# Scalar-engine wait for the transfer-added weight tiles of product P7 in the last feed-forward down projection

A Trainium2 kernel in raw Bass, reviewed for correctness before it was run.

## The reference

~~~python
import jax, jax.numpy as jnp
from jax import lax
import numpy as np
D_MODEL = 1024
BATCH = 1
SEQ = 512
DEPTH = 2
N_MIXERS = 2
N_GLA = (DEPTH + 1) // 2
N_POOL = DEPTH // 2
EPS = 1e-6
D_FF = 2816
GLA_HEADS = 4
GLA_KD = D_MODEL // 2
GLA_VD = D_MODEL
GLA_DK = GLA_KD // GLA_HEADS
GLA_DV = GLA_VD // GLA_HEADS
GATE_RANK = 16
GATE_TAU = 16.0
CHUNK = 64
POOL_WINDOWS = (2, 4, 8, 16)
POOL_GROUPS = len(POOL_WINDOWS)
POOL_GC = D_MODEL // POOL_GROUPS
MEM_LEN = 256
X_HEADS = 4
X_DH = D_MODEL // X_HEADS
kernel_name = "hybrid_gla_pool_macaron_memxattn"
def rmsnorm(x, g):
    xf = x.astype(jnp.float32)
    y = xf * lax.rsqrt(jnp.mean(xf * xf, axis=-1, keepdims=True) + EPS)
    return (y * g.astype(jnp.float32)).astype(x.dtype)
def swiglu_ffn(h, w_gu, w_down):
    g, u = jnp.split(h @ w_gu, 2, axis=-1)
    return (jax.nn.silu(g) * u) @ w_down
def gla_mixer(h, w_in, w_g1, w_g2, b_g, g_onorm, w_out):
    B, S, _ = h.shape
    N = S // CHUNK
    f32 = jnp.float32
    proj = h @ w_in
    q, k, v, r = jnp.split(proj, [GLA_KD, 2 * GLA_KD, 2 * GLA_KD + GLA_VD], axis=-1)
    glog = jax.nn.log_sigmoid(((h @ w_g1) @ w_g2 + b_g).astype(f32)) / GATE_TAU
    def heads(t, dh):
        return t.reshape(B, N, CHUNK, GLA_HEADS, dh).transpose(0, 3, 1, 2, 4).astype(f32)
    q = heads(q, GLA_DK) * (GLA_DK ** -0.5)
    k = heads(k, GLA_DK)
    v = heads(v, GLA_DV)
    b = jnp.cumsum(heads(glog, GLA_DK), axis=3)
    b_last = b[:, :, :, -1:, :]
    b_ref = b[:, :, :, CHUNK // 2 - 1:CHUNK // 2, :]
    A = jnp.einsum('bhnik,bhnjk->bhnij', q * jnp.exp(b - b_ref), k * jnp.exp(b_ref - b))
    causal = jnp.tril(jnp.ones((CHUNK, CHUNK), dtype=bool))
    A = jnp.where(causal, A, 0.0)
    o_intra = jnp.einsum('bhnij,bhnjv->bhniv', A, v)
    q_in = q * jnp.exp(b)
    k_st = k * jnp.exp(b_last - b)
    decay = jnp.exp(b_last[:, :, :, 0, :])
    def step(state, xs):
        qn, kn, vn, dn = xs
        o = jnp.einsum('bhik,bhkv->bhiv', qn, state)
        state = dn[..., None] * state + jnp.einsum('bhjk,bhjv->bhkv', kn, vn)
        return state, o
    xs = tuple(jnp.moveaxis(t, 2, 0) for t in (q_in, k_st, v, decay))
    s0 = jnp.zeros((B, GLA_HEADS, GLA_DK, GLA_DV), f32)
    _, o_inter = lax.scan(step, s0, xs)
    o = o_intra + jnp.moveaxis(o_inter, 0, 2)
    o = o.transpose(0, 2, 3, 1, 4).reshape(B, S, GLA_HEADS, GLA_DV)
    o = rmsnorm(o, g_onorm).reshape(B, S, GLA_VD)
    o = (o * jax.nn.silu(r.astype(f32))).astype(h.dtype)
    return o @ w_out
def causal_window_mean(u, w):
    S = u.shape[1]
    cs = jnp.cumsum(u.astype(jnp.float32), axis=1)
    cs = jnp.pad(cs, ((0, 0), (1, 0), (0, 0)))
    upper = cs[:, 1:]
    lower = jnp.pad(cs, ((0, 0), (w - 1, 0), (0, 0)))[:, :S]
    count = jnp.minimum(jnp.arange(1, S + 1), w).astype(jnp.float32)
    return (upper - lower) / count[None, :, None]
def pool_mixer(h, w_grp, b_grp, scale):
    B, S, _ = h.shape
    groups = []
    for gi, w in enumerate(POOL_WINDOWS):
        u = h[..., gi * POOL_GC:(gi + 1) * POOL_GC]
        groups.append(causal_window_mean(u, w) - u.astype(jnp.float32))
    p = jnp.stack(groups, axis=2).astype(h.dtype)
    y = jnp.einsum('bsgc,gcd->bsgd', p, w_grp) + b_grp
    return y.reshape(B, S, D_MODEL) * scale
def mem_cross_attn(h, mem_n, w_q, w_kv, w_o):
    B, S, _ = h.shape
    q = (h @ w_q).reshape(B, S, X_HEADS, X_DH)
    k, v = jnp.split(mem_n @ w_kv, 2, axis=-1)
    k = k.reshape(B, MEM_LEN, X_HEADS, X_DH)
    v = v.reshape(B, MEM_LEN, X_HEADS, X_DH)
    s = jnp.einsum('bshd,bmhd->bhsm', q, k).astype(jnp.float32) * (X_DH ** -0.5)
    p = jax.nn.softmax(s, axis=-1).astype(h.dtype)
    o = jnp.einsum('bhsm,bmhd->bshd', p, v).reshape(B, S, D_MODEL)
    return o @ w_o
def setup_inputs(seed: int = 0) -> dict:
    key = jax.random.key(seed)
    ks = iter(jax.random.split(key, 40))
    def nrm(shape, fan_in):
        return jax.random.normal(next(ks), shape, jnp.float32) * (fan_in ** -0.5)
    def gain(shape):
        return 1.0 + 0.02 * jax.random.normal(next(ks), shape, jnp.float32)
    def small(shape):
        return 0.01 * jax.random.normal(next(ks), shape, jnp.float32)
    D = D_MODEL
    return {
        "x": jax.random.normal(next(ks), (BATCH, SEQ, D), jnp.float32),
        "mem": jax.random.normal(next(ks), (BATCH, MEM_LEN, D), jnp.float32),
        "n_ffn1": gain((DEPTH, D)),
        "ffn1_w_gu": nrm((DEPTH, D, 2 * D_FF), D),
        "ffn1_w_down": nrm((DEPTH, D_FF, D), D_FF),
        "n_mix": gain((DEPTH, D)),
        "gla_w_in": nrm((N_GLA, D, 2 * GLA_KD + 2 * GLA_VD), D),
        "gla_w_g1": nrm((N_GLA, D, GATE_RANK), D),
        "gla_w_g2": nrm((N_GLA, GATE_RANK, GLA_KD), GATE_RANK),
        "gla_b_g": small((N_GLA, GLA_KD)),
        "gla_onorm": gain((N_GLA, GLA_DV)),
        "gla_w_out": nrm((N_GLA, GLA_VD, D), GLA_VD),
        "pool_w": nrm((N_POOL, POOL_GROUPS, POOL_GC, POOL_GC), POOL_GC),
        "pool_b": small((N_POOL, POOL_GROUPS, POOL_GC)),
        "pool_scale": gain((N_POOL, D)),
        "n_xattn": gain((DEPTH, D)),
        "n_mem": gain((DEPTH, D)),
        "x_w_q": nrm((DEPTH, D, D), D),
        "x_w_kv": nrm((DEPTH, D, 2 * D), D),
        "x_w_o": nrm((DEPTH, D, D), D),
        "n_ffn2": gain((DEPTH, D)),
        "ffn2_w_gu": nrm((DEPTH, D, 2 * D_FF), D),
        "ffn2_w_down": nrm((DEPTH, D_FF, D), D_FF),
        "n_final": gain((D,)),
    }
def reference(x, mem, n_ffn1, ffn1_w_gu, ffn1_w_down, n_mix, gla_w_in, gla_w_g1,
              gla_w_g2, gla_b_g, gla_onorm, gla_w_out, pool_w, pool_b, pool_scale,
              n_xattn, n_mem, x_w_q, x_w_kv, x_w_o, n_ffn2, ffn2_w_gu, ffn2_w_down,
              n_final):
    for i in range(DEPTH):
        x = x + 0.5 * swiglu_ffn(rmsnorm(x, n_ffn1[i]), ffn1_w_gu[i], ffn1_w_down[i])
        h = rmsnorm(x, n_mix[i])
        j = i // N_MIXERS
        if i % N_MIXERS == 0:
            mix = gla_mixer(h, gla_w_in[j], gla_w_g1[j], gla_w_g2[j], gla_b_g[j],
                            gla_onorm[j], gla_w_out[j])
        else:
            mix = pool_mixer(h, pool_w[j], pool_b[j], pool_scale[j])
        x = x + mix
        x = x + mem_cross_attn(rmsnorm(x, n_xattn[i]), rmsnorm(mem, n_mem[i]),
                               x_w_q[i], x_w_kv[i], x_w_o[i])
        x = x + 0.5 * swiglu_ffn(rmsnorm(x, n_ffn2[i]), ffn2_w_gu[i], ffn2_w_down[i])
    return rmsnorm(x, n_final)
_drawn_inputs = setup_inputs
def setup_inputs(seed=0):
    import zlib
    import numpy as np
    out = dict(_drawn_inputs(seed))
    spreads = {}
    factors = {'n_ffn1': 4.032,
     'gla_b_g': 8.0,
     'gla_onorm': 5.109,
     'pool_b': 8.0,
     'pool_scale': 19.359,
     'n_xattn': 8.0,
     'n_mem': 8.0,
     'n_ffn2': 6.351,
     'n_final': 8.442}
    for name, (base, spread) in spreads.items():
        noise = np.random.default_rng([zlib.crc32(name.encode()), seed]).standard_normal(out[name].shape)
        drawn = base * np.exp(spread * noise) if base else spread * noise
        out[name] = __import__('jax').numpy.asarray(drawn.astype(out[name].dtype))
    for name, factor in factors.items():
        out[name] = (out[name] * factor).astype(out[name].dtype)
    return out
~~~

## The kernel before

This version failed with a data race:

~~~text
RaceCondition: Single-core race (core 0)
READ(raw) without proper synchronization with prior op WRITE(raw) that updates mem_loaded to 64, but this READ only waited on mem_loaded >= 48. The prior op is SDMA packets on SWDGE queue 0 (qPoolDynamic) engines 0,1,2,3,4,5,6,7,8,9,10,11,12,13,14,15 (#294 on engine 0).
Prior Instruction I-1776 :  PL DMACopy wait:S[w_lo_ready]>=267 out=[dt.float32@raw_set+3072:[[4096, 128], [512, 2], [1, 512]]] in=[dt.float32@in_ffn2_w_down_set+3146240:[[1024, 128], [131072, 2], [1, 512]]] queue=qPoolDynamic mode=Copy oob_is_err=True cce_op=AluOpType.add single_packet=False ant_dge_precooked=False  update:S[mem_loaded]+=16
Current Instruction I-14881 : ACT Activation wait:S[part_done]>=432 out=[dt.float32r@w_hi_set+1024:[[4096, 128], [1, 1024]]] in=[dt.float32@raw_set+3072:[[4096, 128], [1, 1024]], 0, 1, 0] func=ActivationFunctionType.Copy  update:S[w_hi_ready]++1
~~~

Parts that the change does not touch are left out, as marked.

~~~python
from collections import namedtuple
from contextlib import ExitStack
import concourse.bass as bass
from concourse import mybir
F32 = mybir.dt.float32
F32R = mybir.dt.float32r
I32 = mybir.dt.int32
ALU = mybir.AluOpType
ACT = mybir.ActivationFunctionType
AX_X = mybir.AxisListType.X
P = 128
KB = 1024
def trunk(nc, io, out):
    _, SEQ, D = io.x.shape
    MEM = io.mem.shape[1]
    D_FF = io.ffn1_w_down.shape[1]
    T = SEQ // P
    C = D // P
    FC = D_FF // P
    HEADS = 4
    DK = D // 2 // HEADS
    DV = D // HEADS
    RANK = io.gla_w_g1.shape[2]
    TAU = 16.0
    CH = 64
    DH = D // HEADS
    MT = MEM // P
    EPS = 1e-6
    WINDOWS = (2, 4, 8, 16)
    PAD = WINDOWS[-1]
    RUNS = (1, 1, 2, 1)
    COLS = 256
    assert (SEQ, D, DK, DV, MT, FC) == (512, 1024, P, 2 * P, 2, 22)
    FEEDS = (0, 3, 4, 7)
    HALF = FC // 2
    HALF_GROUPS = ((0, 6), (6, 5))
    KH, TH = C // 2, SEQ // 2
    PLAIN_FIRST = (4, 2, 2, 2)
    PRODUCTS = 7
    P1, P5, P6, P4, P2, P7, P3 = range(PRODUCTS)
    SPOT = {P1: 0, P5: 1, P6: 2, P2: 3, P7: 4, P3: 5, P4: 7}
    SUM_OF = {P5: 0, P7: 1, P6: 2, P4: 3}
    SUM_STEP = {P5: 1, P7: 1, P6: 2, P4: 3}
    X_SUM_OF = {P5: 0, P6: 1, P7: 2, P3: 3}
    LEADING = (P1, P5, P6, P2)
    X_BACK = (11, 13, 15, 17)
    DOWN_ORDER = (P1, P2, P5, P6, P3, P7, P4)
    DOWN_GROUPS = ((0, 4), (4, 4), (8, 3))
    DOWN_TILES = ((0, 2), (2, 2), (4, 2), (6, 2), (8, 2), (10, 1))
    PER = len(DOWN_TILES)
    LAST_TILE = PER * PRODUCTS
    BY_BLOCK = LAST_TILE - 4
    POSTS = {P1: ((0, 0, 1), (1, 0, 1)), P2: ((0, 0, -1), (1, 0, -1)), P5: ((2, 1, 1), (3, 1, 1)),
# ... lines 54 to 104 left out
    CROSS_ORDER = ((("xq", 0), ("xq", 1), ("xq", 2), ("xq", 3), ("xv", 0, 0), ("xv", 0, 1), ("xv", 1, 0), ("xv", 1, 1),
# ... lines 106 to 117 left out
    GLA_ORDER = ("Q0", "K0", ("V", 0, 0), ("V", 0, 1), "R0", "R1", "c0", "Q1", "K1", "R2", "c1", ("V", 1, 0), "t1",
# ... lines 119 to 149 left out
    SLOTS = len(slot_end)
# ... lines 151 to 180 left out
    OUTS, PARTS, DOWN_AREA = placed["outs"], placed["parts"], placed["plain"] % 2
    TRANSFERS = transfers_before(len(mixed_slots))
    H_BASE = {0: 0, 1: 8, 2: 16, 3: 24, 4: 32, 6: 40, 7: 48}
    ctx = ExitStack()
    with ctx:
        def sb(name, shape, dt=F32):
            return ctx.enter_context(nc.sbuf_tensor(name, shape, dt))
        def sem(name):
            return ctx.enter_context(nc.semaphore(name))
        x = sb("x", [P, C, SEQ])
        with ExitStack() as early:
            xg_blocks = early.enter_context(nc.sbuf_tensor("xg_blocks", [P, C // 2, SEQ], F32))
            early.enter_context(nc.sbuf_tensor("between_blocks", [P, MT, D], F32))
            x_turned = early.enter_context(nc.sbuf_tensor("x_turned", [P, T, SEQ], F32))
        with ExitStack() as last_run:
            w_chain = last_run.enter_context(nc.sbuf_tensor("w_chain", [P, HALF, SEQ], F32))
        h_hi, h_lo = sb("h_hi", [P, C, SEQ], F32R), sb("h_lo", [P, C, SEQ], F32R)
        TURNED = (0, 2)
        o_scratch = nc.dram_tensor("o_scratch", [len(TURNED), T, DV, P], F32).ap()
        x_scratch = nc.dram_tensor("x_scratch", [SEQ, D], F32).ap()
        mem_scratch = nc.dram_tensor("mem_scratch", [D, MEM], F32).ap()
        BY_BLOCKS = ((0, 0), (0, 1), (0, 2), (0, 3), (1, 0), (1, 1))
        p_scratch = nc.dram_tensor("p_scratch", [len(BY_BLOCKS), T, MEM, P], F32).ap()
        rms_scratch = nc.dram_tensor("rms_scratch", [T, P], F32).ap()
# ... lines 205 to 210 left out
        with nc.sbuf_tensor("acc_parts", [P, 2, SEQ], F32R) as acc_parts:
# ... lines 212 to 229 left out
        NR = sum(r.shape[0] for r in rows)
# ... lines 231 to 238 left out
        def region(name, offset, shape, dt=F32):
            with ExitStack() as e:
                if offset:
                    e.enter_context(nc.sbuf_tensor(f"below_{name}", [P, offset // 4], F32))
                return e.enter_context(nc.sbuf_tensor(name, shape, dt))
# ... lines 244 to 259 left out
        S = region("S", 52 * KB, [P, 2, DV])
# ... lines 261 to 263 left out
        GR = 2 * RANK
# ... lines 265 to 292 left out
        STORED_BY_ACT = ((0, 3), (1, 1))
# ... lines 294 to 309 left out
        BAND = P + PAD
# ... lines 311 to 328 left out
        ps = ctx.enter_context(nc.psum_tensor("ps", [P, 8, 512], F32))
        names = """first_cols_done identity_ready consts_ready mask_ready
# ... lines 331 to 338 left out
                s_lo_ready v_hi_ready r_silu o_squared o_root o_rms o_hi_ready o_lo_ready
                mem_loaded mem_squared mem_root mem_rms_ready mem_scaled blocks_ready mem_stored m_hi_ready
                m_lo_ready xk_hi_ready xv_hi_ready xq_hi_ready scores_done max_ready neg_max_ready exp_done
                sum_inverted p_ready p_transposed pT_hi_ready pT_lo_ready xo_hi_ready
# ... lines 343 to 356 left out
        OPENED = 16
        T1_OPENED, T3_OPENED = 16 * len(rows), 112
        OUTER_LOADED = 16 * transfers_before(len(mixed_slots))
        FORM_SUMS = OPENED + 16 * len(FEEDS)
        TOKEN_SQUARES = ((0, 0), (0, 1), (1, 0), (1, 1), (1, 2), (1, 3), (0, 2), (0, 3))
# ... lines 362 to 364 left out
        FEED_AFTER = (1, 4, 5)
        X_COUNTED = (5, 6)
        AFTER_SEVEN = {1: 0, 4: 1}
        X_OUT = {2: ("OUT", 1, 0), 3: ("xo", 0, 0), 7: ("xo", 1, 0)}
# ... lines 369 to 377 left out
        RMS_FEEDS = (0, 1, 3, 4, 5, 7)
        SUM_FEEDS = (1,)
        SPREAD_FEEDS = (0, 3, 4, 5, 7)
        TOK_FEEDS = (0, 2, 3, 4, 5, 6, 7)
        IN_BANK = (4, 5, 6, 2, 3, 4, 5, 6)
        FIRST = (0, 1, 2, 3, 4, 6, C)
        PIECES = len(FIRST) - 1
        BAND_BANK = (7, 4, 5, 6)
# ... lines 386 to 431 left out
        FORMS_DONE = {n: form_count(mixed_end(n, 0), P4) for n in range(4) if seven(n)}
        PRODUCTS_DONE = {n: OPENED + PRODUCTS * mixed_end(n, 0) for n in FORMS_DONE}
        CHAIN_ADDED = {0: ((sig.x_stored_even, 0), (sig.x_stored_odd, 0), (sig.x_turned, 0)),
# ... lines 435 to 439 left out
        REST_LOADED = {0: (sig.mask_ready, 1), 1: (sig.gt_lo_ready, 1), 3: (sig.x_sums_ready, OPENED + KH * len(FEEDS))}
        CHAIN_LOADED = {0: ((sig.x_in_dve, 4), (sig.identity_ready, 1), (sig.consts_ready, 4)),
                        1: ((sig.gate_neg, 2), (sig.gate_log, 2), (sig.gate_ln, 2)),
                        3: ((sig.x_in_act, 4), (sig.first_w_hi, PIECES), (sig.t1_loaded, OPENED + 16 * TRANSFERS))}
        ROW_SUMS = {0: (sig.first_cols_done, 1), 1: (sig.z_biased, HEADS), 3: (sig.x_sum_step, FORM_SUMS)}
# ... lines 445 to 447 left out
        RAW_AT = {(P1, 0): 0, (P1, 1): 1, (P2, 0): 2, (P2, 1): 3, (P3, 0): 4, (P3, 1): 5}
# ... lines 449 to 652 left out
        def _(pool):
# ... lines 654 to 780 left out
            def add_down_sums(n):
# ... lines 782 to 804 left out
                def add_third_rows(q):
                    pool.wait_ge(sig.w_lo_ready, w0 + tile(P3, q) + 1)
                    pool.dma_start(rows_of(n, P3, 0)[:, 2 * q:2 * q + 2, :], down[:, 2 * q:2 * q + 2, half_columns(n, 1)],
                                   accum_op=ALU.add).then_inc((T3_ADDED[n][0][0], sig.mem_loaded)[q], 16)
                def add_third(g):
                    if (n, g) == (3, 0):
# ... lines 811 to 833 left out
            pool.wait_ge(sig.form_lo_ready, FORMS_DONE[0] + tile(P7, PER))
            pool.dma_start(mem_tok[:], io.mem[0].rearrange("(t p) d -> p t d", p=P)).then_inc(sig.mem_loaded, 16)
            pool.wait_ge(sig.norm_summed, 1)
            nc.gpsimd.memset(scan_mask[:], 1.0).then_inc(sig.scanmask_ready, 1)
# ... lines 838 to 852 left out
            pool.wait_ge(sig.decay_ready, HEADS)
            pool.dma_start(mem_cols[0][:], mem_scratch.rearrange("(c p) t -> p c t", p=P)).then_inc(sig.mem_loaded, 16)
            load_o(2)
            add_squares(2)
# ... lines 857 to 860 left out
            add_down_sums(1)
            pool.dma_start(mem_cols[1][:], mem_scratch.rearrange("(c p) t -> p c t", p=P)).then_inc(sig.mem_loaded, 16)
            add_run(2, 0)
            add_run(2, 1)
# ... lines 865 to 1413 left out
            cross(1)
            ffn(3)
        @block.scalar
        def _(act):
            def hi_part(out_ap, in_ap, **kw):
                return nc.scalar.activation(out_ap, in_ap, ACT.Copy, **kw)
            def split_hi(s, to, loaded, done, nrows, done_sem=None):
                act.wait_ge(raw_loaded[s], loaded)
                act.wait_ge(sig.part_done if done_sem is None else done_sem, done)
                hi_part(w_hi[:, to, 0:nrows, :], raw[:, s, 0:nrows, :]).then_inc(sig.w_hi_ready, 1)
            def split_next(w):
                if w + 2 < SLOTS:
                    if w + 2 in mixed_slots:
                        for i in LEADING:
                            form_hi(mixed_slots.index(w + 2), i, sig.part_done, slot_end[w])
                        return
                    split_hi(w % 2, area[w + 2], loaded[w + 2], slot_end[w], slot_rows[w + 2])
            def form_hi(m, i, done_sem, done):
                w = mixed_slots[m]
                if i == P5 and by_transfer(m):
                    act.wait_ge(sig.t1_added, T1_OPENED + 16 * (transfers_before(m) + 1))
                elif i == P7 and by_transfer(m):
                    act.wait_ge(sig.t3_added, T3_OPENED + 16 * (transfers_before(m) + 1))
                elif i in SUM_OF:
                    act.wait_ge(sig.w_sum_ready, sum_count(m, SUM_STEP[i]))
                else:
                    act.wait_ge(raw_loaded[w % 2], loaded[w])
                act.wait_ge(done_sem, done)
                hi_part(form(w_hi, w, i), form_source(w, i)).then_inc(sig.w_hi_ready if i == P3 else sig.form_hi_ready, 1)
            def scale_x(f, kk):
                n = KH * FEEDS.index(f) + kk
                act.wait_ge(*x_final(f, kk))
                if f in AFTER_SEVEN:
                    act.wait_ge(sig.form_lo_ready, FORMS_DONE[AFTER_SEVEN[f]] + tile(P7, PER))
                    if kk >= 2:
                        act.wait_ge(sig.x_sum_step, OPENED + 4 * (n - kk) + 3 * (kk - 1))
                elif kk > 0:
                    act.wait_ge(sig.x_sum_step, OPENED + 4 * n)
                elif n > 0:
                    act.wait_ge(sig.form_lo_ready, form_count(mixed_first[n // KH, 0], P4))
                hi_part(x_scaled_of(f, kk)[:], x[:, kk, :], scale=gain(f, kk)).then_inc(sig.x_scaled_ready, 1)
            def x_sums_hi(f, kk):
                n = KH * FEEDS.index(f) + kk
                act.wait_ge(sig.x_sum_step, x_sums_done(f, kk))
                hi_part(s_hi[:, :, kk, :], x_sums_of(f, kk)).then_inc(sig.x_sums_hi_ready, 1)
            def feed_last_pairs(f, pair, split_after):
                if pair == 2:
                    feed(f, 4)
                    feed(f, 5)
                    scale_x(f, 0)
                    split_next(split_after)
                    x_sums_hi(f, 0)
                    scale_x(f, 1)
                else:
                    feed(f, 6)
                    x_sums_hi(f, 1)
                    feed(f, 7)
                    split_next(split_after)
                    scale_x(f, 2)
                    x_sums_hi(f, 2)
                    scale_x(f, 3)
            def mixed_run(n, part):
                m0, end = mixed_first[n, part], mixed_end(n, part)
                before_run = slot_end[mixed_slots[m0] - 1]
                banks, _ = mixed_banks(n, part)
                o = down_out(n, part)
                def high_silu(m, s):
                    act.wait_ge(sig.mixed_dve_step, dve_step(m, C21_TAKEN))
                    nc.scalar.activation(t[:, s % 2, TH:], t[:, s % 2, TH:], ACT.Silu).then_inc(sig.silu_done, 1)
                def half_mid_hi(m, s):
                    if seven(n):
                        return
                    act.wait_ge(sig.mixed_dve_step, dve_step(m, GATED))
                    hi_part(half_hi[:, s % HALF, :], t[:, s % 2, :]).then_inc(sig.mid_hi_ready, 1)
                def plain_mid_hi(s):
                    if seven(n):
                        return
                    act.wait_ge(sig.evacuated, at["gu", n, s].out + 2)
                    hi_part(half_hi[:, s, :], t[:, s % 2, :]).then_inc(sig.mid_hi_ready, 1)
                if part == 0:
                    for s in (PLAIN_FIRST[n] - 2, PLAIN_FIRST[n] - 1):
                        act.wait_ge(sig.evacuated, at["gu", n, s].out + 1)
                        nc.scalar.activation(t[:, s % 2, :], t[:, s % 2, :], ACT.Silu).then_inc(sig.silu_done, 1)
                        if s % 2 == 0:
                            plain_mid_hi(s)
                        else:
                            for i in (P7, P3):
                                form_hi(m0, i, sig.part_done, before_run)
                else:
                    for i in (P7, P3):
                        form_hi(m0, i, sig.part_done, before_run)
                for l in range(end - m0):
                    m, s = m0 + l, l + first_mixed(n, part)
                    following, w = m + 1 < end, mixed_slots[m] + 1
                    act.wait_ge(sig.product_done, product_count(m, P1))
                    if l == 0:
                        act.wait_ge(sig.evacuated, o - 1)
                    if l >= 2:
                        act.wait_ge(sig.mixed_dve_step, dve_step(m - 2, C21_TAKEN))
                    nc.scalar.activation(ps[:, banks[l % 2], 0:TH], ps[:, 6, 0:TH], ACT.Copy).then_inc(sig.mixed_act_step, 1)
                    if l > 0:
                        form_hi(m, P3, sig.product_done, product_count(m - 1, P3))
                    if following:
                        form_hi(m + 1, P1, sig.product_done, product_count(m, P1))
                    act.wait_ge(sig.product_done, product_count(m, P5))
                    if l >= 2:
                        act.wait_ge(sig.mixed_dve_step, dve_step(m - 2, C22_READY))
                    hi_part(sq[:, s % 2, TH:], ps[:, 7, 0:TH]).then_inc(sig.mixed_act_step, 1)
                    if following:
                        for i in (P5, P6):
                            form_hi(m + 1, i, sig.product_done, product_count(m, i))
                    if not following and not seven(n):
                        split_hi(w % 2, area[w], loaded[w], product_count(m, P6), slot_rows[w], sig.product_done)
                    if l == 0:
                        form_hi(m, P4, sig.part_done, before_run)
                    else:
                        form_hi(m, P4, sig.product_done, product_count(m, P4))
                        high_silu(m - 1, s - 1)
                    if following:
                        form_hi(m + 1, P2, sig.product_done, product_count(m, P2))
                    elif seven(n):
                        down_form_hi(n, 0)
                        down_hi(n, 0)
                    act.wait_ge(sig.mixed_dve_step, dve_step(m, C11_TAKEN))
                    nc.scalar.activation(t[:, s % 2, 0:TH], t[:, s % 2, 0:TH], ACT.Silu).then_inc(sig.mixed_act_step, 1)
                    if l > 0:
                        half_mid_hi(m - 1, s - 1)
                    elif part == 0:
                        plain_mid_hi(s - 1)
                    if following:
                        form_hi(m + 1, P7, sig.product_done, product_count(m, P7))
                if seven(n):
                    down_form_hi(n, 1)
                    down_hi(n, 1)
                    for k in (2, 3):
                        down_form_hi(n, k)
                    down_hi(n, 2)
                    high_silu(m, s)
                    return
                split_hi((w + 1) % 2, area[w + 1], loaded[w + 1], product_count(m, P3), slot_rows[w + 1],
                         sig.product_done)
                high_silu(m, s)
                half_mid_hi(m, s)
            def opening():
                split_next(at["gu", 0, 0].slot)
                first_square(3)
                first_root()
                x_sums_hi(0, 0)
                scale_x(0, 1)
                load_silu()
                for c in range(2):
                    act.wait_ge(sig.evacuated, at["gu", 0, 0].out + c + 1)
                    nc.scalar.activation(t[:, c, :], t[:, c, :], ACT.Silu).then_inc(sig.silu_done, 1)
                x_sums_hi(0, 1)
                scale_x(0, 2)
                split_next(at["gu", 0, 1].slot)
                x_sums_hi(0, 2)
                scale_x(0, 3)
                x_sums_hi(0, 3)
                split_next(at["gu", 0, 2].slot)
            def ffn(n, between=None):
                if n == 0:
                    opening()
                else:
                    if FEEDS[n] not in AFTER_SEVEN:
                        norm_root(FEEDS[n])
                        x_sums_hi(FEEDS[n], 3)
                    split_next(at["gu", n, 0].slot)
                    load_silu()
                for part in range(RUNS[n]):
                    mixed_run(n, part)
                    if part == 1 and between is not None:
                        between()
                    if seven(n):
                        down_products(n)
                        continue
                    f = FEED_AFTER[n]
                    for pair in range(C // 2):
                        split_next(at["down", n, part, pair, 0].slot)
                        w = at["down", n, part, pair, 1].slot
                        if part == 1:
                            feed(f, 2 * pair)
                            feed(f, 2 * pair + 1)
                            split_next(w)
                        elif pair < 3:
                            split_next(w)
                        if (n, part, pair) == (2, 1, 1):
                            band_split()
            def down_hi(n, k):
                i, q = DOWN_ORDER[k // PER], k % PER
                g, last_slot = q // 2, mixed_end(n, 0) - 1
                if (i, g) in RAW_AT:
                    r = RAW_AT[i, g]
                    act.wait_ge(raw_loaded[raw_slot(n, r)], raw_count(n, r))
                elif i == P1:
                    act.wait_ge(CHAIN_LOADED[n][2][0], CHAIN_LOADED[n][2][1] + 16)
                elif i in (P2, P3):
                    act.wait_ge(REST_LOADED[n][0], REST_LOADED[n][1] + (16 if i == P2 else 32))
                elif i == P7:
                    if (n, q) == (3, 1):
                        act.wait_ge(sig.mem_loaded, 16 + 16)
                    else:
                        act.wait_ge(T3_ADDED[n][g][0], T3_ADDED[n][g][1] + 16)
                else:
                    act.wait_ge(CHAIN_ADDED[n][g][0], CHAIN_ADDED[n][g][1] + 16 * ((P5, P6, P4).index(i) + 1))
                if k < 4:
                    act.wait_ge(sig.product_done, (product_count(last_slot, P5), product_count(last_slot, P2),
                                                   product_count(last_slot, P3), PRODUCTS_DONE[n])[k])
                else:
                    act.wait_ge(sig.part_done, down_part(n) + 2 * (k - 3))
                hi_part(down_w(n, w_hi, k), down_source(n, k)).then_inc(sig.w_hi_ready, 1)
            def down_form_hi(n, k):
                i, q = DOWN_ORDER[k // PER], k % PER
                last_slot, last_row = mixed_end(n, 0) - 1, sum(DOWN_TILES[q]) - 1
                row_sums, before = ROW_SUMS[n]
                if i in (P1, P2):
                    act.wait_ge(*row_ready(n, last_row + (HALF if i == P2 else 0)))
                elif i in (P5, P4):
                    act.wait_ge(sig.mixed_dve_step, dve_step(last_slot, GATED))
                    act.wait_ge(row_sums, before + HALF)
                else:
                    act.wait_ge(row_sums, before + HALF + PER * (P6, P3, P7).index(i) + q + 1)
                in_ring = k - extra_forms(n)
                if in_ring < 0 and n == 3:
                    act.wait_ge(sig.x_turned, 48 + 16 + 64)
                elif 0 <= in_ring < 8:
                    act.wait_ge(sig.product_done, product_count(last_slot, (P5, P6, P7, P3)[in_ring // 2]))
                elif in_ring >= 8:
                    act.wait_ge(sig.part_done, down_part(n) + 2 * (k - 7 + 2 - extra_forms(n)))
                hi_part(down_forms(n, first_hi_forms, s_hi, k), down_form_source(n, k)).then_inc(sig.form_hi_ready, 1)
            def down_products(n):
                down_hi(n, 3)
                for k in range(LAST_TILE):
                    if k == 12 and n == 3:
                        nc.scalar.activation(idle[:], eps[:], ACT.Sqrt)
                    if k >= 4:
                        down_hi(n, k)
                    if k + 4 < LAST_TILE:
                        down_form_hi(n, k + 4)
                    if n < 3:
                        if k == 4 and n == 0:
                            gates_split()
                        if k == 12:
                            nc.scalar.activation(idle[:], eps[:], ACT.Sqrt)
                        if k == LAST_TILE - 2:
                            if n == 1:
                                scale_x(FEED_AFTER[n], 0)
                                scale_x(FEED_AFTER[n], 1)
                            feed_square(FEED_AFTER[n], 0)
                        continue
                    if k == 18:
                        for tt in (0, 1):
                            token_squares(early(tt), tt, evacuated_after(3, P2) - 1 + tt)
                    if k in (34, 35):
                        tt = k - 34
                        token_squares(1 - early(tt), tt, evacuated_after(3, P3) - 1 + tt)
                        token_root(tt)
                    if k in (37, 38):
                        token_out(k - 37)
                if n == 3:
                    for tt in (2, 3):
                        token_squares(early(tt), tt, evacuated_after(3, P7) - 5 + tt)
                if n < 3:
                    feed_after_products(n)
            def feed_after_products(n):
                f, w = FEED_AFTER[n], first_tile(n) + LAST_TILE
                for m in range(1, KH):
                    feed_square(f, m)
                act.wait_ge(sig.w_lo_ready, w)
                for m in range(KH):
                    act.wait_ge(*x_final(f, m))
                    feed_hi(f, m)
                if n == 1:
                    scale_x(f, 2)
                split_hi(w % 2, area[w], loaded[w], slot_end[w - 3], C)
                if n == 1:
                    scale_x(f, 3)
                for m in range(KH, C):
                    act.wait_ge(*x_final(f, m))
                    feed_hi(f, m)
                for m in range(KH, C):
                    feed_square(f, m)
                if n == 0:
                    sums_hi(f)
                split_hi((w + 1) % 2, area[w + 1], loaded[w + 1], slot_end[w - 1], C)
                norm_root(f)
                if n == 0:
                    return
                for kk in range(KH):
                    x_sums_hi(f, kk)
            def token_out(tt):
                act.wait_ge(sig.tok_ready, len(TOK_FEEDS) + tt + 3)
                act.wait_ge(sig.y_gained, tt + 1 + 2 * (tt // 2))
                ready = token_half(tt, early(tt))
                nc.scalar.activation(ready, ready, ACT.Copy, scale=y_rms[:, tt:tt + 1]).then_inc(sig.y_out_by_act, 1)
                act.wait_ge(sig.y_out_by_act, tt + 1)
                first = early(tt) * SEQ
                act.dma_start(out[0].rearrange("(t p) d -> p t d", p=P)[:, tt, first:first + SEQ], ready)\
                    .then_inc(stored, 16)
            def feed(f, m):
                act.wait_ge(*x_final(f, m))
                if f in H_BASE:
                    feed_hi(f, m)
                feed_square(f, m)
            def feed_hi(f, m):
                hi_part(h_hi[:, m, :], x[:, m, :], scale=gain(f, m)).then_inc(sig.h_hi_ready, 1)
            def feed_square(f, m):
                act.wait_ge(*x_final(f, m))
                if f in AFTER_SEVEN:
                    if C * (f - 1) + m > 3:
                        act.wait_ge(sig.sq_added, C * (f - 1) + max(m - 3, 0))
                elif C * (f - 1) + m >= 2:
                    act.wait_ge(sig.sq_added, C * (f - 1) + m - 1)
                nc.scalar.activation(square_of(f, m), x[:, m, :], ACT.Square).then_inc(sig.sq_ready, 1)
            def first_square(tt):
                if tt == 0:
                    for r in range(PIECES):
                        act.wait_ge(x_loaded[r], 16)
                if tt >= 2:
                    act.wait_ge(sig.tok_squared, tt - 1)
                nc.scalar.activation((t, sq)[tt % 2][:].rearrange("p a b -> p (a b)"), x_tok[:, tt, :], ACT.Square,
                                     scale=float(D) ** -0.5, accum_out=rms_tok[:, tt:tt + 1])\
                  .then_inc(sig.tok_squared, 1)
            def first_root():
                act.wait_ge(sig.tok_squared, T)
                nc.scalar.activation(rms_tok[:], rms_tok[:], ACT.Sqrt, bias=eps[:]).then_inc(sig.tok_root, 1)
            def sums_hi(f):
                if f == SUM_FEEDS[0]:
                    hi_part(mean_r[:], mean_d[:])
                act.wait_ge(sig.sq_added, C * f)
                hi_part(acc_hi, acc[:]).then_inc(sig.acc_hi_ready, 1)
            def norm_roots(f):
                if f in SUM_FEEDS:
                    sums_hi(f)
                norm_root(f)
            def norm_root(f):
                act.wait_ge(sig.norm_summed, f)
                if f in SUM_FEEDS:
                    nc.scalar.activation(rms[:], ps[:, 4, :], ACT.Sqrt, bias=eps[:]).then_inc(sig.norm_root, 1)
                if f in TOK_FEEDS:
                    nc.scalar.activation(rms_tok[:], ps[:, 5, 0:T], ACT.Sqrt, bias=eps[:]).then_inc(sig.tok_root, 1)
            def load_silu():
                nc.scalar.activation(idle[:], eps[:], ACT.Silu)
            def token_squares(half, tt, ready):
                act.wait_ge(sig.evacuated, ready)
                n = TOKEN_SQUARES.index((half, tt))
                if n >= 2:
                    act.wait_ge(sig.tok_squared, T + n - 1)
                nc.scalar.activation(sq[:, n % 2, :], token_half(tt, half), ACT.Square, scale=float(D) ** -0.5,
                                     accum_out=(first_sums if half == early(tt) else last_sums)[:, tt:tt + 1])\
                  .then_inc(sig.tok_squared, 1)
            def token_root(tt):
                act.wait_ge(sig.first_sums_ready, tt // 2 + 1)
                act.wait_ge(sig.tok_squared, T + TOKEN_SQUARES.index((1 - early(tt), tt)) + 1)
                nc.scalar.activation(y_rms[:, tt:tt + 1], last_sums[:, tt:tt + 1], ACT.Sqrt, bias=first_eps[:, tt:tt + 1])\
                  .then_inc(sig.tok_root, 1)
            def part(name, c):
                act.wait_ge(sig.part_done, at[name].part + c + 1)
                return (at[name].out + c) % 4
            def gates_exp():
                for pair, z in enumerate((u, gate[1])):
                    act.wait_ge(sig.gate_neg, pair + 1)
                    nc.scalar.activation(z[:], z[:], ACT.Exp).then_inc(sig.gate_exp, 1)
            def gates_ln():
                for pair, z in enumerate((u, gate[1])):
                    act.wait_ge(sig.gate_exp, pair + 1)
                    nc.scalar.activation(z[:], z[:], ACT.Ln, bias=1.0).then_inc(sig.gate_ln, 1)
            def decayed_qk(h):
                act.wait_ge(sig.diff_ready, h + 1)
                nc.scalar.activation(e[:, 1, :], e[:, 0, :], ACT.Exp, scale=-1.0 / TAU).then_inc(sig.exp_ready, 1)
                nc.scalar.activation(e[:, 0, :], e[:, 0, :], ACT.Exp, scale=1.0 / TAU).then_inc(sig.exp_ready, 1)
                act.wait_ge(sig.cross_diff, h + 1)
                for half, sign in ((0, -1.0), (1, 1.0)):
                    nc.scalar.activation(halves(cross_qk[:])[:, :, half, :], halves(cross_qk[:])[:, :, half, :], ACT.Exp,
                                         scale=sign / TAU).then_inc(sig.cross_exp, 1)
                act.wait_ge(sig.qk_scaled, 2 * h + 2)
                if h > 0:
                    act.wait_ge(sig.a_done, h)
                hi_part(qk_hi[:], e[:]).then_inc(sig.qk_hi_ready, 1)
                act.wait_ge(sig.cross_scaled, 2 * h + 2)
                hi_part(cross_hi[:], cross_qk[:]).then_inc(sig.cross_hi_ready, 1)
                act.wait_ge(sig.last_diff, h + 1)
                nc.scalar.activation(e[:, 0, :], e[:, 0, :], ACT.Exp, scale=1.0 / TAU).then_inc(sig.last_exp, 1)
            def scores_split(h):
                act.wait_ge(sig.a_done, h + 1)
                hi_part(kst_hi[:], ps[:, 4, :].rearrange("p (t d) -> p t d", t=T)).then_inc(sig.kst_hi_ready, 1)
                act.wait_ge(sig.at_ready, h + 1)
                hi_part(am_hi[:], acc[:].rearrange("p (t d) -> p t d", t=T)).then_inc(sig.at_hi_ready, 1)
            def entering_q(h):
                nc.scalar.activation(e[:, 1, :], b[:, h, :], ACT.Exp, scale=1.0 / TAU).then_inc(sig.in_exp, 1)
                if h > 0:
                    act.wait_ge(sig.s_ready, 3 * h)
                nc.scalar.activation(decay[:], b[:, h, :].rearrange("p (n c) -> p n c", c=P)[:, :, P - 1], ACT.Exp,
                                     scale=1.0 / TAU).then_inc(sig.decay_ready, 1)
                act.wait_ge(sig.qin_ready, h + 1)
                hi_part(qin_hi[:], e[:, 1, :]).then_inc(sig.qin_hi_ready, 1)
            def states(h):
                for n in range(T - 1):
                    act.wait_ge(sig.s_ready, 3 * h + n + 1)
                    hi_part(S_hi[:, n, :], S[:, n % 2, :]).then_inc(sig.s_hi_ready, 1)
            def values(pair):
# ... lines 1815 to 1841 left out
            def memory_root():
                act.wait_ge(sig.mem_loaded, 16)
                for mt in range(MT):
                    nc.scalar.activation(mem_blocks[:, mt, :], mem_tok[:, mt, :], ACT.Square,
# ... lines 1846 to 1854 left out
            def memory(i):
                act.wait_ge(sig.mem_loaded, 16 * (i + 2))
                if i == 0:
                    act.wait_ge(sig.kv_done, 3 * HEADS)
# ... lines 1859 to 3180 left out
def kernel(**inputs):
# ... lines 3182 to 3186 left out
    for name, value in inputs.items():
        array = np.ascontiguousarray(value)
        arrays[f"in_{name}"] = array
        io[name] = nc.dram_tensor(f"in_{name}", array.shape, mybir.dt.from_np(array.dtype), kind="ExternalInput").ap()
    shape = arrays["in_x"].shape
    out = nc.dram_tensor("out", shape, F32, kind="ExternalOutput").ap()
# ... lines 3193 to 3196 left out
~~~

## The change

In the last feed-forward block the weights of product P7 are made in place: an accumulating transfer adds a second half of the down matrix onto the rows that P3 has finished with. The first four rows are added by two separate transfers, so that the first tile can be split before the second has landed. The second transfer signals on `mem_loaded`, a semaphore the memory path has finished with by then. The scalar engine waits for that signal, counted from the value the memory loads leave behind, before it takes the high part of the tile.

~~~diff
--- before.py
+++ after.py
@@ -1610,9 +1610,9 @@
                 elif i in (P2, P3):
                     act.wait_ge(REST_LOADED[n][0], REST_LOADED[n][1] + (16 if i == P2 else 32))
                 elif i == P7:
                     if (n, q) == (3, 1):
-                        act.wait_ge(sig.mem_loaded, 16 + 16)
+                        act.wait_ge(sig.mem_loaded, 48 + 16)
                     else:
                         act.wait_ge(T3_ADDED[n][g][0], T3_ADDED[n][g][1] + 16)
                 else:
                     act.wait_ge(CHAIN_ADDED[n][g][0], CHAIN_ADDED[n][g][1] + 16 * ((P5, P6, P4).index(i) + 1))
~~~

## The check

The check is the build for the chip, then a run in the instruction-level simulator with its race detector on. The run must end, and the outputs must be finite and agree with the reference within bounds. The ways it can end:

A. it passes
B. a data race: two accesses to the same memory (SBUF, PSUM or DRAM) that nothing orders, a PSUM bank conflict among them
C. a semaphore race: a wait that different increments can meet, or an increment or clear that is not ordered with a wait and can change what the wait sees
D. deadlock or hang: instructions wait on each other for ever, whether the build finds the cycle, the simulator stops, or the run times out
E. NaN or inf turns up in an output or on the way
F. wrong values: finite, but they differ from the reference by more than the check allows
G. a read of memory that was never written or still holds another tile's data, or an access out of bounds
H. the build refuses the kernel: no space, an operand or instruction that the hardware rules do not allow, or a check of the builder such as low-precision accumulation
I. the chip stops the program with an error

## The review, before the run

The edit changes one wait in `down_hi`, for `(n, q) == (3, 1)` under P7. It only raises a threshold, so it can add ordering but cannot remove any. Three questions remain: is 64 the right value, can it always be reached, and was anything else behind the first error.

**Count on `mem_loaded`.** The visible increments are all Pool transfers of 16:
- `mem_tok` brings it to 16.
- `mem_cols[0]` brings it to 32.
- `mem_cols[1]`, after `add_down_sums(1)`, brings it to 48.
- `add_third_rows(1)` brings it to 64, through `(T3_ADDED[n][0][0], sig.mem_loaded)[q]`.

The tool message agrees: the accumulating DMA "updates mem_loaded to 64". The old `16 + 16` was already met by the memory loads. The 48 in the message matches `memory(1)`, which waits for `16 * (i + 2)`. The new `48 + 16` can be met only when all four transfers have landed.

**Two transfers sharing the semaphore.** The Trainium skill's DMA page warns that in-flight DMAs on one semaphore can fill each other's counts. The fourth transfer is issued only after `sig.w_lo_ready` reaches 267. P3 stands at index 4 of `DOWN_ORDER`. Assuming `tile` numbers tiles in that order, tile(P3, 1) is 25, and 267 = w0 + 26 gives w0 = 241. That low part follows scalar-engine work later than `memory(1)`, which had itself seen 48. So `mem_cols[1]` is complete before the new increments begin. Safe.

**Write after read on `raw`.** The add overwrites P3's rows at offset 3072, 1024 elements per partition. The wait is for the low part of P3's tile 1, which comes after both readers, the high copy and the subtraction. P7 reads exactly those 1024 elements. Safe.

**First half.** Rows 0 and 1 signal on `T3_ADDED[3][0]`, and q = 0 takes the `else` branch with +16. The failed run passed k = 30 before stopping at k = 31. Safe.

**Low part.** The vector engine's low-part code is not shown. If it follows `w_hi_ready`, as the naming suggests, it inherits the scalar engine's new wait. The scalar read was the access reported.

**Deadlock.** The Pool transfer needs P3's tile 25. The scalar engine waits at P7's tile 31 and has issued tiles 0 to 30 by then. Tile 25 does not depend on tile 31. The failed run shows the packets were already issued when the scalar engine got there. No cycle.

**Addresses.** The DMA source offset 3146240 less one layer, 2883584, is 262656 = 256·1024 + 512. That is blocks 2 and 3 in the second column half, which fits `down[:, 2 * q:2 * q + 2, half_columns(n, 1)]`. Destination and source have the same 2 × 512 shape.

**Reuse of `raw`.** `RAW_AT` lists counts 0 to 5 only, so no later raw load in this projection appears to land on these rows. `w_hi` reuse is still held by `part_done` (432 in the message).

**Numerics.** No arithmetic changes. The copy now reads the completed sum.

**Least trusted place.** Ten tiles after k = 31 were not reached in the failed run: P7 with q = 2 to 5 through `T3_ADDED[3][1]` and `[2]`, and P4 through `CHAIN_ADDED` with +48. The token output follows. The tables and most of `add_third` are left out, so another stale base there would show only now. The bases used for P1, P2, P3, P5 and P6 were already exercised in that run. The visible code splits only group 0 of n = 3, which leaves the later groups on their common path.

A 80%, B 9%, C 3%, D 3%, E 1%, F 2%, G 1%, H 0.5%, I 0.5%.

Forecast: A

## The result

The version passed the check. It also gave the right result on a Trainium2 chip.

## Why

The check passed where the earlier version stopped, and the change is one number. The two runs together decide that the old wait was the fault and that the new one is both sufficient and reachable.

**The wait that was changed.** The writer is the Pool transfer in `add_third_rows` with q = 1. It accumulates into `raw_set+3072`, 2 × 512 elements per partition. The reader is the scalar engine's `hi_part` in `down_hi`, which reads the same 1024 elements. P7 has index 5 in `DOWN_ORDER` and `PER` is 6, so this is k = 5·6 + 1 = 31.

The semaphore chosen by `(T3_ADDED[n][0][0], sig.mem_loaded)[q]` says that the add has landed. The printed increments of `mem_loaded` are `mem_tok` (16), `mem_cols[0]` (32), `mem_cols[1]` (48) and this transfer (64). The tool message confirms the last: it "updates mem_loaded to 64".

The old `16 + 16` was met by the memory loads alone. It was also weaker than a wait the scalar engine had made before, since `memory(1)` asks for `16 * (i + 2)`, which is 48. That explains why the message gives 48, not 32, as the strongest wait seen. With `48 + 16` the wait cannot pass before the add is complete.

**Slips around the value.** Any value up to 48 would have left the race in place. A value from 49 to 63 would accept a partial count. The Trainium skill's "DMA: Bandwidth & Descriptors" says that an intermediate value does not tell which bytes have landed. A value above 64 would wait for an increment that no printed line gives. None of these was run, except that the old 32 raced.

**The shared semaphore.** The wait at 64 needs all four transfers in whatever order they land, but the earlier waits on `mem_loaded` are sound only if the loads are finished when the add starts to count. The scalar engine's own wait at 48 in `memory(1)` covers the three loads. The Pool transfer is held by `pool.wait_ge(sig.w_lo_ready, w0 + tile(P3, q) + 1)`, printed as 267 in the message. The step from `memory(1)` to that count runs partly through unprinted lines; the clean run supports it.

**Overwriting P3's rows.** The add writes where P3's weights stood, so it must follow their last reader. The wait on `w_lo_ready` is placed after the low part of P3's tile q. Dropping the `+ 1` would let the add begin one low part too early (not run). The low-part code is not printed.

**No cycle.** In the scalar engine's order the high part of P3's tile 1, k = 4·6 + 1 = 25, stands before k = 31. The Pool transfer needs the low part of that earlier tile, and the wait at k = 31 needs the Pool transfer. Nothing printed makes tile 25 depend on tile 31. The run ended, which closes the question for this program.

**The rest of the projection.** Ten tiles follow k = 31: P7 with q = 2 to 5, which use `T3_ADDED[n][g]` for groups 1 and 2, and P4, which uses `CHAIN_ADDED` with 16·3 = 48. The first run stopped before reporting on them. The second passed them, so the check found no fault in their bases, although the tables themselves are not all printed.

**What is not settled.** No run isolates the shared semaphore from the new count, and how much slack lies between the add and its reader is unknown.

## On a chip

A simulator pass leaves open the real timing of the transfers' completions; here a run on a Trainium2 chip also gave the right result, though one right run does not show every timing. What makes the order independent of timing is the full count of 64: the Trainium skill's "DMA: Bandwidth & Descriptors" says that only the full completion increment means all data has landed.

## The review in hindsight

The forecast was right. The deciding step was the count of every printed increment on `mem_loaded`, 16, 32, 48 and 64, checked against the tool's "updates mem_loaded to 64". It showed that "the new `48 + 16` can be met only when all four transfers have landed". The review also explained the 48 in the message through `memory(1)`.

It named the ten tiles after k = 31 as the least trusted place, which was fair: the earlier run could say nothing about them, and only the pass closed them.

One step was put more firmly than its support. "That low part follows scalar-engine work later than `memory(1)`" was marked safe, while a later paragraph rests the link from high part to low part on naming only. The conclusion held.

## What to carry to other kernels

When a semaphore is used again for a later transfer without being cleared, the wait must start from the total that all its earlier increments leave behind, so list every increment in order and add them up. If the waiting engine has already waited for as much or more on that semaphore, the new wait orders nothing. For a DMA, wait for the full increment, and where a wait counts only some of the transfers on the semaphore, make sure that those have landed before the next one starts to count. After mending the first race reported, look again at whatever comes after it, since the failing run did not judge that part.
